# One-shot prefetch buffers for the first query-projection weights in borrowed SBUF areas

A Trainium2 kernel in raw Bass, reviewed for correctness before it was run.

## The reference

~~~python
import jax, jax.numpy as jnp
from jax import lax
import numpy as np
D_MODEL = 1024
BATCH = 1
SEQ = 512
DEPTH = 2
DEC_BATCH = 8
DEC_SEQ = 1
PAST_LEN = 1024
PAGE_SIZE = 128
N_EVEN = (DEPTH + 1) // 2
N_ODD = DEPTH // 2
D_CONV = D_MODEL // 2
CONV_W = 3
N_HEADS_B = 8
HEAD_DIM_B = (D_MODEL // 2) // N_HEADS_B
D_ATT = N_HEADS_B * HEAD_DIM_B
DILATED_PAIRS = ((128, 1), (512, 4), (2048, 16))
WINDOW_MAX = max(w for w, _ in DILATED_PAIRS)
ATT_BLOCK = 128
NEG_INF = -1e30
POOL_WINDOWS = (2, 4, 8, 16)
POOL_GROUP = D_MODEL // len(POOL_WINDOWS)
POOL_STATE = max(POOL_WINDOWS) - 1
PEER_HEADS = 8
PEER_QDIM = 256
PEER_HALF = PEER_QDIM // 2
N_KEYS = 128
N_EXPERTS = N_KEYS * N_KEYS
PEER_TOPK = 16
PEER_CHUNK = 256
NORM_EPS = 1e-6
kernel_name = 'hybrid_conv_dilated_pool_peer_step'
def rms_norm(x, g):
    x32 = x.astype(jnp.float32)
    r = lax.rsqrt(jnp.mean(x32 * x32, axis=-1, keepdims=True) + NORM_EPS)
    return (x32 * r).astype(x.dtype) * g
def split_projection(h, w_in):
    p = h @ w_in
    cuts = [D_CONV, 2 * D_CONV, 3 * D_CONV, 3 * D_CONV + D_ATT, 3 * D_CONV + 2 * D_ATT]
    return jnp.split(p, cuts, axis=-1)
def gated_short_conv(gate_b, u_hist, conv_w):
    T = gate_b.shape[1]
    y = conv_w[0] * u_hist[:, 0:T]
    for i in range(1, CONV_W):
        y = y + conv_w[i] * u_hist[:, i:i + T]
    return gate_b * y
def to_heads(t):
    return t.reshape(t.shape[0], t.shape[1], N_HEADS_B, HEAD_DIM_B)
def dilated_branch_prompt(q, k, v, window, dil):
    b, S, H, hd = q.shape
    n_back = window // dil
    L = S // dil
    nb = -(-L // ATT_BLOCK)
    pad_end = nb * ATT_BLOCK - L
    def residues(t):
        return t.reshape(b, L, dil, H, hd).transpose(0, 2, 1, 3, 4).reshape(b * dil, L, H, hd)
    qb = jnp.pad(residues(q), ((0, 0), (0, pad_end), (0, 0), (0, 0))).reshape(b * dil, nb, ATT_BLOCK, H, hd)
    def band(t):
        tb = jnp.pad(residues(t), ((0, 0), (ATT_BLOCK, pad_end), (0, 0), (0, 0)))
        tb = tb.reshape(b * dil, nb + 1, ATT_BLOCK, H, hd)
        return jnp.concatenate([tb[:, :-1], tb[:, 1:]], axis=2)
    kb, vb = band(k), band(v)
    s = jnp.einsum('bnqhd,bnkhd->bnhqk', qb, kb)
    qi = jnp.arange(ATT_BLOCK)[:, None]
    ki = jnp.arange(2 * ATT_BLOCK)[None, :]
    dist = qi + ATT_BLOCK - ki
    key_pos = (jnp.arange(nb) * ATT_BLOCK - ATT_BLOCK)[:, None, None] + ki[None]
    mask = ((dist >= 0) & (dist <= n_back))[None] & (key_pos >= 0)
    s = jnp.where(mask[None, :, None], s, NEG_INF)
    m = jnp.max(s, axis=-1, keepdims=True)
    p = jnp.exp(s - m)
    den = jnp.sum(p, axis=-1)
    o = jnp.einsum('bnhqk,bnkhd->bnqhd', p, vb) / den.transpose(0, 1, 3, 2)[..., None]
    lse = (m[..., 0] + jnp.log(den)).transpose(0, 1, 3, 2)
    o = o.reshape(b * dil, nb * ATT_BLOCK, H, hd)[:, :L]
    lse = lse.reshape(b * dil, nb * ATT_BLOCK, H)[:, :L]
    o = o.reshape(b, dil, L, H, hd).transpose(0, 2, 1, 3, 4).reshape(b, S, H, hd)
    lse = lse.reshape(b, dil, L, H).transpose(0, 2, 1, 3).reshape(b, S, H)
    return o, lse
def dilated_branch_sample(q, k_all, v_all, window, dil, wb):
    T = q.shape[1]
    n_back = window // dil
    idx = wb + jnp.arange(T)[:, None] - jnp.arange(n_back + 1)[None, :] * dil
    valid = idx >= 0
    idx = jnp.maximum(idx, 0)
    kg = k_all[:, idx]
    vg = v_all[:, idx]
    s = jnp.einsum('bthd,btjhd->bhtj', q, kg)
    s = jnp.where(valid[None, None], s, NEG_INF)
    m = jnp.max(s, axis=-1, keepdims=True)
    p = jnp.exp(s - m)
    den = jnp.sum(p, axis=-1)
    o = jnp.einsum('bhtj,btjhd->bthd', p, vg) / den.transpose(0, 2, 1)[..., None]
    lse = (m[..., 0] + jnp.log(den)).transpose(0, 2, 1)
    return o, lse
def combine_branches(branches):
    o = jnp.stack([br[0] for br in branches])
    lse = jnp.stack([br[1] for br in branches])
    wts = jax.nn.softmax(lse, axis=0)
    return jnp.sum(wts[..., None] * o, axis=0)
def even_mixer_prompt(h, w_in, conv_w, w_out):
    b, S, _ = h.shape
    gate_b, gate_c, xv, q, k, v = split_projection(h, w_in)
    u_hist = jnp.pad(gate_c * xv, ((0, 0), (CONV_W - 1, 0), (0, 0)))
    y_a = gated_short_conv(gate_b, u_hist, conv_w)
    q, k, v = to_heads(q), to_heads(k), to_heads(v)
    qf = q.astype(jnp.float32) * HEAD_DIM_B ** -0.5
    kf, vf = k.astype(jnp.float32), v.astype(jnp.float32)
    y_b = combine_branches([dilated_branch_prompt(qf, kf, vf, w, d) for w, d in DILATED_PAIRS])
    y_b = y_b.reshape(b, S, D_ATT).astype(h.dtype)
    out = jnp.concatenate([y_a, y_b], axis=-1) @ w_out
    wb = min(WINDOW_MAX, S)
    return out, u_hist[:, -(CONV_W - 1):], k[:, S - wb:], v[:, S - wb:]
def even_mixer_sample(h, conv_state, k_state, v_state, w_in, conv_w, w_out):
    b, T, _ = h.shape
    gate_b, gate_c, xv, q, k, v = split_projection(h, w_in)
    u_hist = jnp.concatenate([conv_state.astype(h.dtype), gate_c * xv], axis=1)
    y_a = gated_short_conv(gate_b, u_hist, conv_w)
    q, k, v = to_heads(q), to_heads(k), to_heads(v)
    wb = k_state.shape[1]
    k_all = jnp.concatenate([k_state.astype(h.dtype), k], axis=1)
    v_all = jnp.concatenate([v_state.astype(h.dtype), v], axis=1)
    qf = q.astype(jnp.float32) * HEAD_DIM_B ** -0.5
    kf, vf = k_all.astype(jnp.float32), v_all.astype(jnp.float32)
    y_b = combine_branches([dilated_branch_sample(qf, kf, vf, w, d, wb) for w, d in DILATED_PAIRS])
    y_b = y_b.reshape(b, T, D_ATT).astype(h.dtype)
    out = jnp.concatenate([y_a, y_b], axis=-1) @ w_out
    return out, u_hist[:, -(CONV_W - 1):], k_all[:, -wb:], v_all[:, -wb:]
def pool_mix(u, pool_w, pool_b, pool_scale, n_out):
    b, L, _ = u.shape
    u32 = u.astype(jnp.float32)
    csum = jnp.concatenate([jnp.zeros_like(u32[:, :1]), jnp.cumsum(u32, axis=1)], axis=1)
    rows = jnp.arange(1, L + 1, dtype=jnp.float32)
    groups = []
    for g, w in enumerate(POOL_WINDOWS):
        c = csum[:, :, g * POOL_GROUP:(g + 1) * POOL_GROUP]
        lagged = jnp.pad(c[:, :L + 1 - w], ((0, 0), (w - 1, 0), (0, 0)))
        mean = (c[:, 1:] - lagged) / jnp.minimum(rows, w)[None, :, None]
        groups.append(mean - u32[:, :, g * POOL_GROUP:(g + 1) * POOL_GROUP])
    y = jnp.stack(groups, axis=2)[:, L - n_out:].astype(u.dtype)
    y = jnp.einsum('btgc,gcd->btgd', y, pool_w) + pool_b
    return y.reshape(b, n_out, D_MODEL) * pool_scale
def peer_ffn(h, wq, subkeys, u_tab, v_tab):
    b, T, D = h.shape
    n = b * T
    chunk = min(PEER_CHUNK, n)
    n_chunks = -(-n // chunk)
    hc = jnp.pad(h.reshape(n, D), ((0, n_chunks * chunk - n), (0, 0))).reshape(n_chunks, chunk, D)
    sk = subkeys.astype(jnp.float32)
    def retrieve(hb):
        q = (hb @ wq).astype(jnp.float32).reshape(chunk, PEER_HEADS, 2, PEER_HALF)
        s = jnp.einsum('nhcd,hckd->nhck', q, sk)
        sv, si = lax.top_k(s, PEER_TOPK)
        cand = (sv[:, :, 0, :, None] + sv[:, :, 1, None, :]).reshape(chunk, PEER_HEADS, PEER_TOPK * PEER_TOPK)
        cs, ci = lax.top_k(cand, PEER_TOPK)
        i1 = jnp.take_along_axis(si[:, :, 0], ci // PEER_TOPK, axis=-1)
        i2 = jnp.take_along_axis(si[:, :, 1], ci % PEER_TOPK, axis=-1)
        expert = i1 * N_KEYS + i2
        g = jax.nn.softmax(cs, axis=-1)
        act = jax.nn.gelu(jnp.einsum('nd,nhkd->nhk', hb, u_tab[expert]).astype(jnp.float32), approximate=False)
        return jnp.einsum('nhk,nhkd->nd', (g * act).astype(hb.dtype), v_tab[expert])
    out = lax.map(retrieve, hc)
    return out.reshape(n_chunks * chunk, D)[:n].reshape(b, T, D)
def setup_inputs(seed: int = 0) -> dict:
    key = jax.random.key(seed)
    ks = jax.random.split(key, 20)
    f32 = jnp.float32
    wb = min(WINDOW_MAX, PAST_LEN)
    def nrm(k, shape, scale):
        return jax.random.normal(k, shape, f32) * scale
    return {
        'x_prompt': nrm(ks[0], (BATCH, SEQ, D_MODEL), 1.0),
        'x_sample': nrm(ks[1], (DEC_BATCH, DEC_SEQ, D_MODEL), 1.0),
        'state_conv': nrm(ks[2], (N_EVEN, DEC_BATCH, CONV_W - 1, D_CONV), 1.0),
        'state_win_k': nrm(ks[3], (N_EVEN, DEC_BATCH, wb, N_HEADS_B, HEAD_DIM_B), 1.0),
        'state_win_v': nrm(ks[4], (N_EVEN, DEC_BATCH, wb, N_HEADS_B, HEAD_DIM_B), 1.0),
        'state_pool': nrm(ks[5], (N_ODD, DEC_BATCH, POOL_STATE, D_MODEL), 1.0),
        'norm_mix': 1.0 + nrm(ks[6], (DEPTH, D_MODEL), 0.1),
        'w_in_ab': nrm(ks[7], (N_EVEN, D_MODEL, 3 * D_CONV + 3 * D_ATT), D_MODEL ** -0.5),
        'conv_w': nrm(ks[8], (N_EVEN, CONV_W, D_CONV), 0.5),
        'w_out_ab': nrm(ks[9], (N_EVEN, D_CONV + D_ATT, D_MODEL), (D_CONV + D_ATT) ** -0.5),
        'pool_w': nrm(ks[10], (N_ODD, len(POOL_WINDOWS), POOL_GROUP, POOL_GROUP), POOL_GROUP ** -0.5),
        'pool_b': nrm(ks[11], (N_ODD, len(POOL_WINDOWS), POOL_GROUP), 0.01),
        'pool_scale': 1.0 + nrm(ks[12], (N_ODD, D_MODEL), 0.1),
        'norm_ffn': 1.0 + nrm(ks[13], (DEPTH, D_MODEL), 0.1),
        'peer_wq': nrm(ks[14], (DEPTH, D_MODEL, PEER_HEADS * PEER_QDIM), D_MODEL ** -0.5),
        'peer_subkeys': nrm(ks[15], (DEPTH, PEER_HEADS, 2, N_KEYS, PEER_HALF), PEER_HALF ** -0.5),
        'peer_u': nrm(ks[16], (DEPTH, N_EXPERTS, D_MODEL), D_MODEL ** -0.5),
        'peer_v': nrm(ks[17], (DEPTH, N_EXPERTS, D_MODEL), 0.2),
        'norm_final': 1.0 + nrm(ks[18], (D_MODEL,), 0.1),
    }
def reference(x_prompt, x_sample, state_conv, state_win_k, state_win_v, state_pool,
              norm_mix, w_in_ab, conv_w, w_out_ab, pool_w, pool_b, pool_scale,
              norm_ffn, peer_wq, peer_subkeys, peer_u, peer_v, norm_final):
    xp, xs = x_prompt, x_sample
    conv_p, conv_s, wk_p, wk_s, wv_p, wv_s, pool_p, pool_s = [], [], [], [], [], [], [], []
    for l in range(DEPTH):
        hp = rms_norm(xp, norm_mix[l])
        hs = rms_norm(xs, norm_mix[l])
        if l % 2 == 0:
            e = l // 2
            op, cp, kp, vp = even_mixer_prompt(hp, w_in_ab[e], conv_w[e], w_out_ab[e])
            osm, cs, ksm, vsm = even_mixer_sample(hs, state_conv[e], state_win_k[e], state_win_v[e],
                                                  w_in_ab[e], conv_w[e], w_out_ab[e])
            conv_p.append(cp); conv_s.append(cs)
            wk_p.append(kp); wk_s.append(ksm)
            wv_p.append(vp); wv_s.append(vsm)
        else:
            o = l // 2
            op = pool_mix(hp, pool_w[o], pool_b[o], pool_scale[o], hp.shape[1])
            pool_p.append(hp[:, -POOL_STATE:])
            hcat = jnp.concatenate([state_pool[o].astype(hs.dtype), hs], axis=1)
            osm = pool_mix(hcat, pool_w[o], pool_b[o], pool_scale[o], hs.shape[1])
            pool_s.append(hcat[:, -POOL_STATE:])
        xp = xp + op
        xs = xs + osm
        xp = xp + peer_ffn(rms_norm(xp, norm_ffn[l]), peer_wq[l], peer_subkeys[l], peer_u[l], peer_v[l])
        xs = xs + peer_ffn(rms_norm(xs, norm_ffn[l]), peer_wq[l], peer_subkeys[l], peer_u[l], peer_v[l])
    y_prompt = rms_norm(xp, norm_final)
    y_sample = rms_norm(xs, norm_final)
    return (y_prompt, y_sample, jnp.stack(conv_p), jnp.stack(conv_s), jnp.stack(wk_p), jnp.stack(wk_s),
            jnp.stack(wv_p), jnp.stack(wv_s), jnp.stack(pool_p), jnp.stack(pool_s))
_drawn_inputs = setup_inputs
def setup_inputs(seed=0):
    import zlib
    import numpy as np
    out = dict(_drawn_inputs(seed))
    spreads = {}
    factors = {'pool_b': 6.141}
    for name, (base, spread) in spreads.items():
        noise = np.random.default_rng([zlib.crc32(name.encode()), seed]).standard_normal(out[name].shape)
        drawn = base * np.exp(spread * noise) if base else spread * noise
        out[name] = __import__('jax').numpy.asarray(drawn.astype(out[name].dtype))
    for name, factor in factors.items():
        out[name] = (out[name] * factor).astype(out[name].dtype)
    return out
~~~

## The kernel before

This version passed the check below.

Parts that the change does not touch are left out, as marked.

~~~python
import concourse.bass as bass
from concourse import mybir
from concourse.alu_op_type import AluOpType as ALU
from contextlib import ExitStack
import math
f32 = mybir.dt.float32
u32 = mybir.dt.uint32
i32 = mybir.dt.int32
ACT = mybir.ActivationFunctionType
AX = mybir.AxisListType
P = 128
D = 1024
KD = D // P
SEQ = 512
T = SEQ // P
B = 8
L = 2
NH = 8
HD = 64
DA = NH * HD
CA = DA // P
PAST = 1024
PH = 8
HC = 2 * PH
NK = 128
NE = NK * NK
TOP = 16
EPS = 1e-6
NEG = -1e30
LOWEST = -3.0e38
POOL_W = (2, 4, 8, 16)
NG = len(POOL_W)
GW = D // NG
PS = max(POOL_W) - 1
WC = P
NW = 2
NW_FIRST = 4
BT = T // 2
BN = BT * P
HT_N = BN + B
NB = 5
ACC_BANKS = (6, 4)
SLOTS = 8
ROW = 2 * D
DVE_LAG = 3
ADD_AT = 3
LEAD = 6
RUN = 3
RUNS = 3
COPIED = 112 * RUN * RUNS
DIAGS = 4
SETS = 4
PAIRS = TOP // 2
LOW = PH * B
OLDER, OLDEST = 96, 32
NKV = 4
NS = 2 * P + 1
TASKS = T * PH + 1
NORMS = ((1, 2, 0), (1, 2, 0), (3, 4), (3, 4), (1, 2), (1, 2), (3, 4, 0), (3, 4, 0), (1,), (2,), (3,), (4,), (0,))
FINAL = 8
GAINS = range(2, FINAL)
GROW = 32
def has_sample(l, b):
    return (l, b) in ((0, 0), (1, 1))
REPEATED = ((1, 0), (1, 1))
OUTPUTS_AT = {9: (0,), 10: (1, 2), 11: (3, 4), 12: (5,), 13: (6,), 14: (7,)}
def whole_pieces(l, b):
    out = []
    e = 4 * l + 2 * b
    def norm(e):
        if e in GAINS:
            out.append((("gain", e), 1.5))
        n = 1 if l == 0 else 0.4
        out.extend((("squares", e, j), n) for j in range(len(NORMS[e])))
        out.append((("root", e), n))
        out.extend((("normed", e, j), n) for j in range(len(NORMS[e])))
    def transposed(e):
        for j in range(BT):
# ... lines 79 to 83 left out
    if (l, b) == (0, 0):
# ... lines 85 to 101 left out
        for m in range(BT * NH + 1):
# ... lines 103 to 114 left out
            else:
# ... lines 116 to 121 left out
                if m == BT * NH:
                    out.append((("gathered",), 1))
        for c in range(KD):
            out.append((("wo", b, c), 2.8))
            if c in (4, KD - 1):
# ... lines 127 to 192 left out
EARLY = 4
# ... lines 194 to 197 left out
AHEAD = TOP // 2
HALF = TOP // 2
# ... lines 200 to 222 left out
AGENDA = agenda()
# ... lines 224 to 232 left out
CLOSING = closing()
# ... lines 234 to 242 left out
def jobs_of(piece):
    kind = piece[0]
    if kind in ("hT", "p", "v", "kn", "vn", "vs", "wo", "wt", "skT", "pp", "pps", "pl", "q", "sc"):
        return [piece]
    if kind == "small":
# ... lines 248 to 259 left out
        if m >= 1 and (m - 1) % NH == NH - 1:
            out.append(("yT", b, (m - 1) // NH))
        return out
    if kind == "qrep":
        return [piece]
    if kind in ("rep", "gain"):
        return [(kind, piece[1], half) for half in range(2)]
    if kind == "scored_sample":
        return [("ssT",)]
    if kind == "weights":
        return [("spT",)]
    return []
def all_pieces():
    return [piece for l in range(L) for b in range(2) for piece, _ in pieces(l, b)]
def chunk_list():
    return [piece for piece in all_pieces() if piece[0] in ("p", "v", "wo", "q")]
def pair_homes():
    chunks = chunk_list()
    cut = chunks.index(("q", 0, 0, 0)) // 2
    last, homes, after = {}, [], {}
    for n in range(len(chunks) // 2):
        usable = range(NW_FIRST if n < cut else NW)
        home = min(usable, key=lambda b: last.get(b, b - NW_FIRST))
        if home in last:
            after[last[home]] = n
        last[home] = n
        homes.append((home, sum(h == home for h, _ in homes)))
    return homes, after
def psum_jobs():
    names = [job for piece in all_pieces() for job in jobs_of(piece)]
    cut = names.index(("hT", 3, 0, 0))
    uses, jobs = [0] * NB, {}
    at = -1
    for i, name in enumerate(names):
        at = (at + 1) % (NB if i < cut else NB - 1)
        jobs[name] = (at, uses[at])
        uses[at] += 1
    return jobs
def build(nc, x_prompt, x_sample, state_conv, state_win_k, state_win_v, state_pool, norm_mix, w_in_ab,
          conv_w, w_out_ab, pool_w, pool_b, pool_scale, norm_ffn, peer_wq, peer_subkeys, peer_uv,
          norm_final, y_prompt, y_sample, conv_prompt, conv_sample, win_k_prompt, win_k_sample,
          win_v_prompt, win_v_sample, pool_prompt, pool_sample):
    JOBS = psum_jobs()
    ctx = ExitStack()
    with ctx:
        def sb(name, shape, dt=f32):
            return ctx.enter_context(nc.sbuf_tensor(name, shape, dt))
        def sem(name):
            return ctx.enter_context(nc.semaphore(name))
        X = sb("X", [P, T + 1, D])
        H = sb("H", [P, (T + 1) * D])
        Hv = H[:, :].rearrange("p (s d) -> p s d", d=D)
        HT = sb("HT", [P, KD, HT_N])
        SC = sb("SC", [P, T * HC * NK + 2 * NK])
        RING = sb("RING", [P, SLOTS * ROW])
        WCH = sb("WCH", [P, NW, 2, KD, WC])
        KT = sb("KT", [P, CA, SEQ])
        VN = sb("VN", [P, T, DA])
        YT = sb("YT", [P, KD, HT_N])
        SKT = sb("SKT", [P, HC, NK])
        G = sb("G", [P, D])
        ident = sb("ident", [P, P])
        COUNT = sb("COUNT", [P, T, P])
        MASKED = sb("MASKED", [P, T, P])
        POOL_CUR = sb("POOL_CUR", [P, NG, P])
        POOL_PREV = sb("POOL_PREV", [P, NG, P])
        POOL_FIRST = sb("POOL_FIRST", [P, NG, P])
        POOL_STATE_M = sb("POOL_STATE_M", [P, NG, B])
        POOL_NEW_M = sb("POOL_NEW_M", [P, NG, B])
# ... lines 329 to 336 left out
        u_last = sb("u_last", [P, CA, 2])
        pT_s = sb("pT_s", [P, KD, B])
        ss = sb("ss", [P, T + 1])
        rstd = sb("rstd", [P, T + 1])
# ... lines 341 to 345 left out
        W = sb("W", [P, 4 * 2 * NK])
# ... lines 347 to 366 left out
        rows = RING[:, :].rearrange("p (s n) -> p s n", n=ROW)
        hrep = (H[:, BT * D + D:BT * D + 2 * D], KT[:, :, :].rearrange("p c n -> p (c n)")[:, 0:D])
        KV = 2 * DA
        kv = RING[:, 0:NKV * KV].rearrange("p (a t n) -> p a t n", a=NKV, t=2)
# ... lines 371 to 379 left out
        SPT = SPT_all.rearrange("p (t n) -> p t n", t=2)[:, :, 0:B * B * NH].rearrange("p t (b n) -> p t b n", b=B)
        o += 2 * B * block_step
        wch_first = RING[:, o:o + (NW_FIRST - NW) * 2 * KD * WC].rearrange("p (w t k n) -> p w t k n", w=NW_FIRST - NW, t=2, k=KD)
        o += (NW_FIRST - NW) * 2 * KD * WC
        vT = X[:, 3:5, :].rearrange("p s d -> p (s d)")[:, 0:CA * HT_N].rearrange("p (c n) -> p c n", c=CA)
        q_s, k_s, v_s, unew, v_own = (RING[:, o + n * DA:o + (n + 1) * DA] for n in range(5))
# ... lines 386 to 408 left out
        UW = BN + 2
        o = BT * HC * NK
        uT = SC[:, o:o + CA * UW].rearrange("p (c n) -> p c n", c=CA)
        o += CA * UW
        qT = SC[:, o:o + CA * BN].rearrange("p (c n) -> p c n", c=CA)
        o += CA * BN
        Y = SC[:, o:o + 2 * DA].rearrange("p (a n) -> p a n", a=2)
        S = H[:, 3 * D:4 * D].rearrange("p (a n) -> p a n", a=2)
        PT = H[:, 4 * D:5 * D].rearrange("p (a n) -> p a n", a=2)
# ... lines 418 to 420 left out
        sc_s = YTf[:, 2 * HT_N:2 * HT_N + 4 * NK].rearrange("p (a c k) -> p a c k", a=2, c=2)
        pT = [SC[:, b * BT * HC * NK:b * BT * HC * NK + BT * D].rearrange("p (t c n) -> p t c n", t=BT, c=KD)
              for b in range(2)]
        prev_rows = YTf[:, 2 * HT_N + 4 * NK:2 * HT_N + 4 * NK + D]
        poolw = KT[:, :, :].rearrange("p c n -> p (c n)").rearrange("p (g k n) -> p g k n", g=NG, k=2)
        pscale = VN[:, 0:2, :].rearrange("p a n -> p (a n)")
        pbias = VN[:, 2:4, :].rearrange("p a n -> p (a n)")
        HTf = HT[:, :, :].rearrange("p k n -> p (k n)")
        sk_nat1 = HTf[:, 0:HC * P].rearrange("p (h d) -> p h d", h=HC)
        pstate = HTf[:, 0:D]
        SCt = SC[:, 0:T * HC * NK].rearrange("p (t h k) -> p t h k", t=T, h=HC)
        sc64 = SC[:, T * HC * NK:T * HC * NK + 2 * NK]
        dist = COUNT[:, :, :].bitcast(i32)
        tplus1 = cand[:, 0:P]
        window = cand[:, P:2 * P]
        POOL_STEPS = 8 + 5 * NG
        o += 2 * DA
        S_all = SC[:, o:o + 2 * B * NH].rearrange("p (t b h) -> p t b h", t=2, b=B)
        o += 2 * B * NH
        SP_ = SC[:, o:o + NS]
        o += NS
        assert o <= T * HC * NK
        CHUNKS = chunk_list()
        HOMES, AFTER = pair_homes()
        PSUM = ctx.enter_context(nc.psum_tensor("PSUM", [P, 8, 512], f32))
        bank_full = [sem(f"bank_full{b}") for b in range(NB)]
        bank_emptied = [sem(f"bank_emptied{b}") for b in range(NB)]
        x_loaded = sem("x_loaded")
        x2_loaded = sem("x2_loaded")
        g_loaded = sem("g_loaded")
        small_loaded = sem("small_loaded")
        sk_loaded = sem("sk_loaded")
        w_loaded = [sem(f"w_loaded{n}") for n in range(NW_FIRST)]
        kv_loaded = [sem(f"kv_loaded{n}") for n in range(NKV)]
        pool_loaded = sem("pool_loaded")
        sample_moved = [sem(f"sample_moved{n}") for n in range(2)]
        repeat_ready = sem("repeat_ready")
        own_stored = sem("own_stored")
        tail_stored = sem("tail_stored")
        state_loaded = sem("state_loaded")
        stored = sem("stored")
        pool_stored = sem("pool_stored")
        kstage_stored = [sem(f"kstage_stored{n}") for n in range(2)]
        cache_copied = [sem(f"cache_copied{n}") for n in range(2)]
        pool_consts = sem("pool_consts")
        consts = sem("consts")
        dve_chain = sem("dve_chain")
        squares_ready = sem("squares_ready")
        root_ready = sem("root_ready")
        rows_normed = sem("rows_normed")
        sel_ready = sem("sel_ready")
        own_scored = sem("own_scored")
        own_weighed = sem("own_weighed")
        max_ready = sem("max_ready")
# ... lines 475 to 498 left out
        def bank(name):
            return PSUM[:, JOBS[name][0], :]
        def wait_full(eng, name):
            b, use = JOBS[name]
            eng.wait_ge(bank_full[b], use + 1)
        def emptied(ins, name):
            ins.then_inc(bank_emptied[JOBS[name][0]], 1)
        def wait_emptied(eng, name):
            b, use = JOBS[name]
            eng.wait_ge(bank_emptied[b], use + 1)
        def task(l, i, h):
            return l * TASKS + i * PH + h
        def sample_task(l):
            return l * TASKS + T * PH
        def unit(l, n):
            return l * (T + 1) + n
        def accumulator(n):
            return ACC_BANKS[0 if n < BT or n % 2 else 1]
        def rows_by(e, n=None):
            return sum(len(slots) for slots in NORMS[:e]) + (len(NORMS[e]) if n is None else n)
        def pair_buffer(home):
            return WCH[:, home, :, :, :] if home < NW else wch_first[:, home - NW, :, :, :]
        def wait_chunk(eng, piece):
            n, which = divmod(CHUNKS.index(piece), 2)
            home, use = HOMES[n]
            eng.wait_ge(w_loaded[home], 16 * (use + 1))
            return pair_buffer(home)[:, which, :, :]
        block = ctx.enter_context(nc.Block())
        @block.sync
        def _(sp):
            stores = [0]
            def store(out, src):
                stores[0] += 16
                sp.dma_start(out, src).then_inc(stored, 16)
            def load_pair(n):
                piece = CHUNKS[2 * n]
                if piece[0] == "p":
                    src = w_in_ab[0, ("bcxqkv".index(piece[2]) * CA + piece[3]) // 2]
                elif piece[0] == "v":
                    src = w_in_ab[0, (5 * CA + piece[2]) // 2]
                elif piece[0] == "wo":
                    src = w_out_ab[0, piece[2] // 2]
                else:
                    src = peer_wq[piece[1], piece[3] // 2]
                home = HOMES[n][0]
                sp.dma_start(pair_buffer(home), src).then_inc(w_loaded[home], 16)
            def load_norm(e):
                if e:
                    sp.wait_ge(rows_normed, rows_by(e - 1))
                src = norm_final.unsqueeze(0) if e == FINAL else (norm_ffn if e % 2 else norm_mix)[e // 4:e // 4 + 1, :]
                if e in GAINS:
                    sp.dma_start(G[GROW:GROW + 1, :], src).then_inc(g_loaded, 16)
                else:
                    sp.dma_start(G[:], src.to_broadcast([P, D])).then_inc(g_loaded, 16)
            def load_kv(n):
                b, a = n % B, n % NKV
                cache = state_win_k if n < B else state_win_v
                if n >= NKV:
                    if n - NKV < B:
                        sp.wait_ge(k_scored, n - NKV + 1)
                    else:
                        sp.wait_ge(so_done, n - NKV - B + 1)
                sp.dma_start(kv[:, a, 0, :], cache[0, b, PAST - P:PAST, :]).then_inc(kv_loaded[a], 16)
                sp.dma_start(kv[0:OLDER, a, 1, :], cache[0, b, PAST - 4 * P:PAST, :].rearrange("(r s) n -> r s n", s=4)[0:OLDER, 0, :]).then_inc(kv_loaded[a], 16)
                sp.dma_start(kv[OLDER:P, a, 1, :], cache[0, b, 0:PAST - 4 * P, :].rearrange("(r s) n -> r s n", s=16)[:, 0, :]).then_inc(kv_loaded[a], 16)
            def front(piece):
                kind = piece[0]
                if piece in CHUNKS and CHUNKS.index(piece) % 2 and CHUNKS.index(piece) // 2 in AFTER:
                    wait_full(sp, piece)
                    load_pair(AFTER[CHUNKS.index(piece) // 2])
                if kind == "normed" and piece[2] == len(NORMS[piece[1]]) - 1:
                    load_norm(piece[1] + 1)
                if kind == "v" and piece[2] == CA - 1:
                    for c in range(CA):
                        wait_emptied(sp, ("v", piece[1], c))
                    for t in range(BT * piece[1], BT * piece[1] + BT):
                        store(win_v_prompt[0, t * P:(t + 1) * P, :], VN[:, t, :])
                if kind == "vn":
                    wait_emptied(sp, piece)
                    store(win_v_prompt[0, piece[2] * P:(piece[2] + 1) * P, :], VN[:, piece[2], :])
                if kind == "kn":
                    t = piece[1] * BT + piece[2]
                    wait_emptied(sp, piece)
                    sp.dma_start(win_k_prompt[0, t * P:(t + 1) * P, :], Y[:, t % 2, :]).then_inc(kstage_stored[t % 2], 16)
                if piece[0:3] == ("p", 0, "q") and piece[3] % 2 == 1:
                    load_kv(piece[3] // 2)
                if piece[0:3] == ("p", 0, "k") and piece[3] % 2 == 1:
                    load_kv(2 + piece[3] // 2)
                if piece == ("own",):
# ... lines 588 to 600 left out
                if piece == ("tails", 0):
                    wait_emptied(sp, ("kns",))
                    wait_emptied(sp, ("vs",))
                    wait_emptied(sp, ("us",))
                    for out, src in ((win_k_sample[0, :, PAST - 1, :], k_s), (win_v_sample[0, :, PAST - 1, :], v_s),
                                     (conv_sample[0, :, 1, :], unew)):
                        sp.dma_start(out, src[0:B, :]).then_inc(own_stored, 16)
                if piece == ("tails", 1):
                    wait_emptied(sp, ("utail",))
# ... lines 610 to 623 left out
                if piece == ("squares", 6, 0):
                    wait_full(sp, ("q", 1, 0, HC - 1))
                    sp.dma_start(pstate[0:B * PS, :], state_pool[0].rearrange("b j n -> (b j) n")).then_inc(state_loaded, 16)
                if piece == ("normed", 6, len(NORMS[6]) - 1):
                    sp.dma_start(pool_prompt[0, 0, :, :], Hv[P - PS:P, T, :]).then_inc(pool_stored, 16)
                    sp.dma_start(pool_sample[0, :, PS - 1, :], Hv[0:B, 0, :]).then_inc(pool_stored, 16)
# ... lines 630 to 633 left out
            load_norm(0)
            for n in range(NW_FIRST):
                load_pair(n)
            sp.dma_start(conv_rows, conv_w[0].rearrange("i (c p) -> (i c) p", p=P)).then_inc(small_loaded, 16)
            sp.dma_start(conv_st_rows, state_conv[0].rearrange("b j n -> (b j) n")).then_inc(small_loaded, 16)
# ... lines 639 to 653 left out
        def _(pool):
# ... lines 655 to 679 left out
            pace = ([("p", 0, "q", 0), ("p", 0, "q", 3), ("p", 0, "k", 2), ("p", 0, "v", 0), ("p", 0, "v", 2)]
                    + [("p", 0, kind, c) for kind in "cxb" for c in (1, 3)]
                    + [("so", 2), ("so", 5), ("so", 7), ("wo", 0, 1), ("wo", 0, 4)])
            n = 0
            for src, out in ((state_win_k, win_k_sample), (state_win_v, win_v_sample)):
                for b in range(B):
                    if pace[n][0] == "so":
# ... lines 687 to 691 left out
                    for lo, hi, q in ((0, COPIED, RUNS), (COPIED, PAST - 1, 1)):
                        to, source = (rows.rearrange("(q a r) n -> a q (r n)", q=q, r=RUN)
                                      for rows in (out[0, b, lo:hi, :], src[0, b, lo + 1:hi + 1, :]))
                        pool.dma_start(to, source).then_inc(cache_copied[n % 2], 16)
                    n += 1
            def gather(tau, k):
                use = first(tau) + k
                if use >= SLOTS:
                    pool.wait_ge(v_freed, use - SLOTS + 1)
                at = pidx[:, k:k + 1] if is_sample(tau) else idx[:, tau % SETS, k:k + 1]
                pool.indirect_dma_start(
                    rows[:, use % SLOTS, :], None, peer_uv.rearrange("l e n -> (l e) n"),
                    bass.IndirectOffsetOnAxis(ap=at, axis=0),
                ).then_inc(landed[use % SLOTS], 16)
            pool.wait_ge(ring_cleared, 1)
            for tau in range(L * TASKS):
                pool.wait_ge(idx_ready, tau + 1)
                for k in range(steps(tau)):
                    gather(tau, k)
        @block.tensor
        def _(pe):
            opened = []
            def open_bank(name):
                b, use = JOBS[name]
                assert use == sum(JOBS[other][0] == b for other in opened), name
                opened.append(name)
                if use:
                    pe.wait_ge(bank_emptied[b], use)
                return PSUM[:, b, :]
            def close_bank(ins, name):
                ins.then_inc(bank_full[JOBS[name][0]], 1)
            def transposes(name, width, pieces):
                out = open_bank(name)
                for n, src in enumerate(pieces):
                    rows, cols = src.shape
                    last = nc.tensor.transpose(out[0:cols, n * width:n * width + rows], src, ident[0:rows, 0:rows])
                close_bank(last, name)
            def chunks(row, n=4):
                return [row[:, c * P:(c + 1) * P] for c in range(n)]
            def wait_rows(l, b, e):
                for j in range(BT):
                    for half in range(2):
                        wait_emptied(pe, ("hT", e, j, half))
                if has_sample(l, b):
                    wait_emptied(pe, ("hT", e, "s", 0))
            def across(piece, opens, width, rows=HT):
                w = wait_chunk(pe, piece)
                out = open_bank(piece) if opens else bank(piece)
                for k in range(KD // 2) if opens else range(KD // 2, KD):
                    last = nc.tensor.matmul(out[:, 0:width], w[:, k, :], rows[:, k, 0:width],
                                            start=(k == 0), stop=(k == KD - 1))
                if not opens:
                    close_bank(last, piece)
            def along(piece, rows, tiles, sample):
                w = wait_chunk(pe, piece)
                out = open_bank(piece)
                for j in range(tiles + sample):
                    m = P if j < tiles else B
                    for k in range(KD):
                        last = nc.tensor.matmul(out[0:m, j * P:(j + 1) * P], rows[:, k, j * P:j * P + m], w[:, k, :],
                                                start=(k == 0), stop=(k == KD - 1))
                close_bank(last, piece)
            def scores(b, m):
                j, h = divmod(m, NH)
                t = b * BT + j
                lo = HD * (h % 2)
                out = open_bank(("s", b, m))
                close_bank(nc.tensor.matmul(out[:, 0:(t + 1) * P], qT[lo:lo + HD, h // 2, j * P:(j + 1) * P],
                                            KT[lo:lo + HD, h // 2, 0:(t + 1) * P], start=True, stop=True), ("s", b, m))
            def weighted(b, m):
                j, h = divmod(m, NH)
                t = b * BT + j
                wait_emptied(pe, ("pT", b, m))
                if h == 0 and t >= 1:
                    pe.wait_ge(y_normed, t)
                for kt in range(t + 1):
                    last = nc.tensor.matmul(PSUM[:, 5, h * HD:(h + 1) * HD], PT[:, m % 2, kt * P:(kt + 1) * P],
                                            VN[:, kt, h * HD:(h + 1) * HD], start=(kt == 0), stop=(kt == t))
                last.then_inc(y_done, 1)
                if h == NH - 1:
                    pe.wait_ge(y_normed, t + 1)
# ... lines 773 to 781 left out
            def gather_heads():
                pe.wait_ge(own_weighed, 1)
                pe.wait_ge(sy_masked, 1)
                for c in range(CA):
                    out = PSUM[:, 6, c * B:(c + 1) * B]
                    nc.tensor.matmul(out, v_own[0:B, c * P:(c + 1) * P], ident[0:B, 0:B], start=True, stop=False)
                    last = nc.tensor.matmul(out, masked[:, c * P:(c + 1) * P], by_sample, start=False, stop=True)
                last.then_inc(sy_done, 1)
            def sample_query(b):
# ... lines 791 to 793 left out
                out = open_bank(("qrep", b))
                close_bank(nc.tensor.matmul(out[:, :], sel[0:B, b, :], q_s[0:B, :], start=True, stop=True), ("qrep", b))
            def sample_scores():
                pe.wait_ge(k_scored, B)
                pe.wait_ge(own_scored, 1)
                out = open_bank(("ssT",))
                for c in range(2):
                    nc.tensor.transpose(out[0:B * NH, c * P:(c + 1) * P],
                                        S_all[:, c, :, :].rearrange("p b h -> p (b h)"), ident[:])
                close_bank(nc.tensor.matmul(out[0:B * NH, 2 * P:NS], own_column, ones[0:B, :], start=True, stop=True), ("ssT",))
            def sample_weights():
                pe.wait_ge(sprobs_ready, 1)
                out = open_bank(("spT",))
                for c in range(2):
                    nc.tensor.transpose(out[:, c * B * NH:(c + 1) * B * NH], SP_[0:B * NH, c * P:(c + 1) * P],
                                        ident[0:B * NH, 0:B * NH])
                close_bank(nc.tensor.matmul(out[0:B, 2 * B * NH:2 * B * NH + NH], by_sample, own_probs, start=True, stop=True),
                           ("spT",))
            def sample_output(b):
# ... lines 813 to 816 left out
                for c in range(2):
                    last = nc.tensor.matmul(PSUM[0:B * NH, 7, :], SPT[:, c, b, :], kv[:, n % NKV, c, :],
                                            start=(b == 0 and c == 0), stop=(b == B - 1 and c == 1))
                last.then_inc(so_done, 1)
            def pooled(b, j, half):
# ... lines 822 to 824 left out
                for c in range(4):
# ... lines 826 to 828 left out
                    o_ = out[:, c * P:(c + 1) * P]
                    last = nc.tensor.matmul(o_, Hv[:, t + 1, cols], (POOL_CUR if t else POOL_FIRST)[:, g, :],
                                            start=True, stop=(t == 0))
                    if t:
                        if (b, j) == (1, 0):
                            pe.wait_ge(prev_saved, 1)
                        last = nc.tensor.matmul(o_, before[:, cols], POOL_PREV[:, g, :], start=False, stop=True)
                close_bank(last, ("pp", b, j, half))
            def pooled_sample():
# ... lines 838 to 875 left out
            def front(piece):
# ... lines 877 to 956 left out
                if kind == "wt":
                    b, j, half = piece[1:]
                    for c in range(4 * half, 4 * half + 4):
                        wait_emptied(pe, ("wo", b, c))
                    at, n = (BN, B) if j == "s" else (j * P, P)
                    transposes(piece, P, [HT[:, c, at:at + n] for c in range(4 * half, 4 * half + 4)])
# ... lines 963 to 996 left out
            def accumulate(n, tau, k, out_n, opens, closes):
                use = first(tau) + k
                pe.wait_ge(diag_ready, use + 1)
                for half in range(2):
                    last = nc.tensor.matmul(PSUM[0:out_n, accumulator(n) + half, :], diag[:, use % DIAGS, 0:out_n],
# ... lines 1002 to 1036 left out
        def _(act):
            def copy_out(name, out, src, scale=1.0):
                wait_full(act, name)
                emptied(nc.scalar.activation(out, src, ACT.Copy, scale=scale), name)
            def wide(name, n=4, width=P):
                return bank(name)[:, 0:n * width].rearrange("p (c n) -> p c n", c=n)
            def two_tiles(piece, n=P):
# ... lines 1044 to 1140 left out
            def diagonal(tau, k):
# ... lines 1142 to 1145 left out
                if k == 0:
                    act.wait_ge(weights_ready, tau + 1)
                act.wait_ge(dot_done, use + 1)
                chain(nc.scalar.activation(act_h[:, st, column], dots[:, st, column], ACT.Gelu))
                chain(nc.scalar.activation(gate[:, st, column], act_h[:, st, column], ACT.Copy, scale=weight))
                if use >= DIAGS:
                    act.wait_ge(v_freed, use - DIAGS + 1)
                nc.scalar.activation(diag[:, use % DIAGS, 0:n], selector, ACT.Copy,
                                     scale=gate[:, st, column]).then_inc(diag_ready, 1)
# ... lines 1155 to 1174 left out
        def _(dve):
# ... lines 1176 to 1180 left out
            V = nc.vector
# ... lines 1182 to 1354 left out
            def sample_maximum():
                R = B * NH
# ... lines 1357 to 1359 left out
            def sample_probs():
                R = B * NH
# ... lines 1362 to 1368 left out
            def sample_weights():
                R = B * NH
# ... lines 1371 to 1384 left out
            def sample_gathered():
                dve.wait_ge(sy_done, 1)
                V.tensor_copy(YT[:, CA:2 * CA, BN:HT_N],
                              PSUM[:, 6, 0:CA * B].rearrange("p (c b) -> p c b", c=CA)).then_inc(sy_moved, 1)
            def projected(b, j, half):
# ... lines 1390 to 1403 left out
                dve.wait_ge(pool_loaded, 48)
                step(V.tensor_tensor(out, out, pbias[0:n, cols], ALU.add))
                step(V.tensor_tensor(out, out, pscale[0:n, cols], ALU.mult))
                emptied(V.tensor_tensor(X[0:n, s, cols], out, X[0:n, s, cols], ALU.add), piece)
                wait_emptied(dve, piece)
            def key_scores(l, b, hc):
                piece = ("sc", l, b, hc)
                h = hc // 2
                wait_full(dve, piece)
                last = V.tensor_copy(SCt[:, b * BT:(b + 1) * BT, hc, :],
                                     bank(piece)[:, 0:BN].rearrange("p (t k) -> p t k", t=BT))
                if has_sample(l, b):
                    if h >= 2 or l:
                        dve.wait_ge(sample_moved[h % 2], 32 * (PH // 2 * l + h // 2))
                    last = V.tensor_copy(sc_s[0:B, h % 2, hc % 2, :], bank(piece)[0:B, BN:BN + NK])
                emptied(last, piece)
            def front(piece):
                kind = piece[0]
                if kind == "squares":
                    if piece[1:] == (2, 0):
                        dve.wait_ge(x2_loaded, 16 * BT)
                    if piece[1:] == (3, 0):
                        dve.wait_ge(tail_stored, 16)
                    if piece[1:] == (7, 0):
                        dve.wait_ge(pool_stored, 32)
                    if piece[1] >= FINAL:
                        dve.wait_ge(acc_added, unit(1, piece[1] - FINAL) + 1)
                    squares(*piece[1:])
                if kind == "normed":
                    normed_rows(*piece[1:])
                if kind == "small":
                    conv_consts()
                    attention_consts()
                if piece[0:2] == ("wo", 0) and piece[2] < NG:
                    pool_matrix(piece[2])
                if kind == "own":
                    own_score()
                if kind == "p" and piece[2] == "x":
                    conv_input(piece[1], piece[3])
                if kind == "p" and piece[2] == "b":
                    convolved(piece[1], piece[3])
                if kind == "attend":
                    attend(*piece[1:])
# ... lines 1447 to 1471 left out
                if kind == "sc":
                    key_scores(*piece[1:])
            def search(part, src, st, offset, paired):
                sums = cand.rearrange("p (a b) -> p a b", a=TOP)
                sc = src.rearrange("p (c k) -> p c k", c=2)
                if part == 0:
                    step(V.max(sv[:, 0, 0:8], sc[:, 0, :]))
                if part == 1:
                    step(V.max_index(si[:, 0, 0:8], sv[:, 0, 0:8], sc[:, 0, :]))
                    step(V.match_replace(scw[:, 0, :], sv[:, 0, 0:8], sc[:, 0, :], LOWEST))
                if part == 2:
                    step(V.max(sv[:, 0, 8:16], scw[:, 0, :]))
                    step(V.max_index(si[:, 0, 8:16], sv[:, 0, 8:16], scw[:, 0, :]))
                if part == 3:
                    step(V.max(sv[:, 1, 0:8], sc[:, 1, :]))
                    step(V.max_index(si[:, 1, 0:8], sv[:, 1, 0:8], sc[:, 1, :]))
                if part == 4:
                    step(V.match_replace(scw[:, 1, :], sv[:, 1, 0:8], sc[:, 1, :], LOWEST))
                    step(V.max(sv[:, 1, 8:16], scw[:, 1, :]))
                if part == 5:
                    step(V.max_index(si[:, 1, 8:16], sv[:, 1, 8:16], scw[:, 1, :]))
                    step(V.tensor_tensor(sums, sv[:, 0, :].unsqueeze(2).to_broadcast([P, TOP, TOP]),
                                         sv[:, 1, :].unsqueeze(1).to_broadcast([P, TOP, TOP]), ALU.add))
                if part == 6:
                    step(V.max(cs[:, st, 0:8], cand))
                    step(V.max_index(ci[:, 0:8], cs[:, st, 0:8], cand))
                if part == 7:
                    step(V.match_replace(candw, cs[:, st, 0:8], cand, LOWEST))
                    step(V.max(cs[:, st, 8:16], candw))
                if part == 8:
                    V.tensor_scalar(ncs[:, st:st + 1], cs[:, st, 0:1], -1.0, None, ALU.mult).then_inc(cs_ready, 1)
                    step(V.max_index(ci[:, 8:16], cs[:, st, 8:16], candw))
                if part == 9:
                    step(V.tensor_scalar(cij[:, 0, :], ci[:], 4, None, ALU.logical_shift_right))
                    step(V.tensor_scalar(cij[:, 1, :], ci[:], TOP - 1, None, ALU.bitwise_and))
                    step(V.tensor_copy(cijf[:], cij[:]))
                if part == 10:
                    step(V.tensor_copy(sif[:], si[:]))
                    step(V.tensor_tensor(onehot[:], cijf[:].unsqueeze(3).to_broadcast([P, 2, TOP, TOP]),
# ... lines 1511 to 1522 left out
            def product(tau, row, k):
                use = first(tau) + k
                u = rows[:, use % SLOTS, 0:D]
                dve.wait_ge(landed[use % SLOTS], 16 * (use // SLOTS + 1))
                V.tensor_tensor_reduce(out=u, in0=u, in1=row, scale=1.0, scalar=0.0, op0=ALU.mult, op1=ALU.add,
                                       accum_out=dots[:, tau % SETS, k:k + 1]).then_inc(dot_done, 1)
# ... lines 1529 to 1551 left out
            NT = 2 * NK
# ... lines 1553 to 1612 left out
_INS = ["x_prompt", "x_sample", "state_conv", "state_win_k", "state_win_v", "state_pool", "norm_mix", "w_in_ab",
        "conv_w", "w_out_ab", "pool_w", "pool_b", "pool_scale", "norm_ffn", "peer_wq", "peer_subkeys", "peer_uv",
        "norm_final"]
_OUTS = [("y_prompt", (1, SEQ, D)), ("y_sample", (B, 1, D)), ("conv_prompt", (1, 1, 2, DA)),
# ... lines 1617 to 1619 left out
def kernel(**inputs):
# ... lines 1621 to 1625 left out
    for name in _INS:
# ... lines 1627 to 1639 left out
        args.append(nc.dram_tensor(f"in_{name}", a.shape, mybir.dt.from_np(a.dtype), kind="ExternalInput").ap())
    for name, shape in _OUTS:
        args.append(nc.dram_tensor(f"out_{name}", shape, f32, kind="ExternalOutput").ap())
# ... lines 1643 to 1651 left out
~~~

## The change

After the early phase, the ring goes back to the expert gather and only two weight-pair buffers remain for the query projection of layer 0, first half. The change adds four more pair buffers, each used once, in space that is idle at that moment: the upper half of `SC`, two rows of `H`, and the halves of `VN` and `KT` that belong to the second half of the prompt. All four are loaded when the first output-projection chunk has finished, so the tensor engine finds these weights in place. One pair is split over `VN` and `KT`, and the vector engine holds back its next write to the borrowed `H` rows until the weights there have been used.

~~~diff
--- before.py
+++ after.py
@@ -34,8 +34,10 @@
 PS = max(POOL_W) - 1
 WC = P
 NW = 2
 NW_FIRST = 4
+NW_ONCE = 4
+ONCE_AT = ("wo", 0, 0)
 BT = T // 2
 BN = BT * P
 HT_N = BN + B
 NB = 5
@@ -277,8 +279,12 @@
     chunks = chunk_list()
     cut = chunks.index(("q", 0, 0, 0)) // 2
     last, homes, after = {}, [], {}
     for n in range(len(chunks) // 2):
+        once = n - cut - NW
+        if 0 <= once < NW_ONCE:
+            homes.append((NW_FIRST + once, 1))
+            continue
         usable = range(NW_FIRST if n < cut else NW)
         home = min(usable, key=lambda b: last.get(b, b - NW_FIRST))
         if home in last:
             after[last[home]] = n
@@ -449,9 +455,9 @@
         x2_loaded = sem("x2_loaded")
         g_loaded = sem("g_loaded")
         small_loaded = sem("small_loaded")
         sk_loaded = sem("sk_loaded")
-        w_loaded = [sem(f"w_loaded{n}") for n in range(NW_FIRST)]
+        w_loaded = [sem(f"w_loaded{n}") for n in range(NW_FIRST + NW_ONCE)]
         kv_loaded = [sem(f"kv_loaded{n}") for n in range(NKV)]
         pool_loaded = sem("pool_loaded")
         sample_moved = [sem(f"sample_moved{n}") for n in range(2)]
         repeat_ready = sem("repeat_ready")
@@ -516,14 +522,29 @@
             return ACC_BANKS[0 if n < BT or n % 2 else 1]
         def rows_by(e, n=None):
             return sum(len(slots) for slots in NORMS[:e]) + (len(NORMS[e]) if n is None else n)
         def pair_buffer(home):
-            return WCH[:, home, :, :, :] if home < NW else wch_first[:, home - NW, :, :, :]
+            once = home - NW_FIRST
+            if home < NW:
+                return WCH[:, home, :, :, :]
+            if home < NW_FIRST:
+                return wch_first[:, home - NW, :, :, :]
+            area = H[:, 3 * D:5 * D] if once == 2 else SC[:, (2 + once) * 2 * D:(3 + once) * 2 * D]
+            return area.rearrange("p (t k n) -> p t k n", t=2, k=KD)
+        def split_chunk(which):
+            return VN[:, BT:T, :].rearrange("p a (b n) -> p a b n", n=WC) if which == 0 else \
+                KT[:, :, BN:SEQ].rearrange("p c (b n) -> p c b n", n=WC)
+        def chunk_column(home, which, k):
+            if home == NW_FIRST + 3:
+                part = split_chunk(which)
+                per = KD // part.shape[1]
+                return part[:, k // per, k % per, :]
+            return pair_buffer(home)[:, which, k, :]
         def wait_chunk(eng, piece):
             n, which = divmod(CHUNKS.index(piece), 2)
             home, use = HOMES[n]
-            eng.wait_ge(w_loaded[home], 16 * (use + 1))
-            return pair_buffer(home)[:, which, :, :]
+            eng.wait_ge(w_loaded[home], 16 * (use + 1) if home < NW_FIRST + 3 else 32)
+            return [chunk_column(home, which, k) for k in range(KD)]
         block = ctx.enter_context(nc.Block())
         @block.sync
         def _(sp):
             stores = [0]
@@ -540,9 +561,15 @@
                     src = w_out_ab[0, piece[2] // 2]
                 else:
                     src = peer_wq[piece[1], piece[3] // 2]
                 home = HOMES[n][0]
-                sp.dma_start(pair_buffer(home), src).then_inc(w_loaded[home], 16)
+                if home == NW_FIRST + 3:
+                    for which in range(2):
+                        part = split_chunk(which)
+                        sp.dma_start(part, src[:, which, :, :].rearrange("p (a b) n -> p a b n", a=part.shape[1])
+                                     ).then_inc(w_loaded[home], 16)
+                else:
+                    sp.dma_start(pair_buffer(home), src).then_inc(w_loaded[home], 16)
             def load_norm(e):
                 if e:
                     sp.wait_ge(rows_normed, rows_by(e - 1))
                 src = norm_final.unsqueeze(0) if e == FINAL else (norm_ffn if e % 2 else norm_mix)[e // 4:e // 4 + 1, :]
@@ -562,8 +589,13 @@
                 sp.dma_start(kv[0:OLDER, a, 1, :], cache[0, b, PAST - 4 * P:PAST, :].rearrange("(r s) n -> r s n", s=4)[0:OLDER, 0, :]).then_inc(kv_loaded[a], 16)
                 sp.dma_start(kv[OLDER:P, a, 1, :], cache[0, b, 0:PAST - 4 * P, :].rearrange("(r s) n -> r s n", s=16)[:, 0, :]).then_inc(kv_loaded[a], 16)
             def front(piece):
                 kind = piece[0]
+                if piece == ONCE_AT:
+                    wait_full(sp, piece)
+                    for n in range(len(HOMES)):
+                        if HOMES[n][0] >= NW_FIRST:
+                            load_pair(n)
                 if piece in CHUNKS and CHUNKS.index(piece) % 2 and CHUNKS.index(piece) // 2 in AFTER:
                     wait_full(sp, piece)
                     load_pair(AFTER[CHUNKS.index(piece) // 2])
                 if kind == "normed" and piece[2] == len(NORMS[piece[1]]) - 1:
@@ -737,9 +769,9 @@
             def across(piece, opens, width, rows=HT):
                 w = wait_chunk(pe, piece)
                 out = open_bank(piece) if opens else bank(piece)
                 for k in range(KD // 2) if opens else range(KD // 2, KD):
-                    last = nc.tensor.matmul(out[:, 0:width], w[:, k, :], rows[:, k, 0:width],
+                    last = nc.tensor.matmul(out[:, 0:width], w[k], rows[:, k, 0:width],
                                             start=(k == 0), stop=(k == KD - 1))
                 if not opens:
                     close_bank(last, piece)
             def along(piece, rows, tiles, sample):
@@ -747,9 +779,9 @@
                 out = open_bank(piece)
                 for j in range(tiles + sample):
                     m = P if j < tiles else B
                     for k in range(KD):
-                        last = nc.tensor.matmul(out[0:m, j * P:(j + 1) * P], rows[:, k, j * P:j * P + m], w[:, k, :],
+                        last = nc.tensor.matmul(out[0:m, j * P:(j + 1) * P], rows[:, k, j * P:j * P + m], w[k],
                                                 start=(k == 0), stop=(k == KD - 1))
                 close_bank(last, piece)
             def scores(b, m):
                 j, h = divmod(m, NH)
@@ -1421,8 +1453,9 @@
                 kind = piece[0]
                 if kind == "squares":
                     if piece[1:] == (2, 0):
                         dve.wait_ge(x2_loaded, 16 * BT)
+                        wait_full(dve, ("q", 0, 0, 2 * (NW + 2) + 1))
                     if piece[1:] == (3, 0):
                         dve.wait_ge(tail_stored, 16)
                     if piece[1:] == (7, 0):
                         dve.wait_ge(pool_stored, 32)
~~~

## The check

The check is the build for the chip, then a run in the instruction-level simulator with its race detector on. The run must end, and the outputs must be finite and agree with the reference within bounds. The ways it can end:

A. it passes
B. a data race: two accesses to the same memory (SBUF, PSUM or DRAM) that nothing orders, a PSUM bank conflict among them
C. a semaphore race: a wait that different increments can meet, or an increment or clear that is not ordered with a wait and can change what the wait sees
D. deadlock or hang: instructions wait on each other for ever, whether the build finds the cycle, the simulator stops, or the run times out
E. NaN or inf turns up in an output or on the way
F. wrong values: finite, but they differ from the reference by more than the check allows
G. a read of memory that was never written or still holds another tile's data, or an access out of bounds
H. the build refuses the kernel: no space, an operand or instruction that the hardware rules do not allow, or a check of the builder such as low-precision accumulation
I. the chip stops the program with an error

## The review, before the run

**Semaphore counts on the new homes (least trusted).** In `pair_homes`, `use` is the zero-based count of earlier uses of a home: `homes.append((home, sum(h == home for h, _ in homes)))`. The first use gets 0, and `wait_chunk` asks for `16 * (use + 1)`, which is 16.

The new branch writes `homes.append((NW_FIRST + once, 1))`. For homes 4, 5 and 6, `wait_chunk` takes the branch `16 * (use + 1) if home < NW_FIRST + 3`, so it waits for 32.

Increments per home:
- `load_pair` does one `sp.dma_start(pair_buffer(home), src).then_inc(w_loaded[home], 16)` for homes 4 to 6, which gives 16.
- Home 7 issues two DMAs of 16, which gives 32 and matches its `else 32`.

A second load of homes 4 to 6 would be needed, so every visible caller was checked:
- The opening `for n in range(NW_FIRST): load_pair(n)` covers pairs 0 to 3, in homes 0 to 3.
- The `AFTER` path never names these pairs, because the branch `continue`s before touching `last` or `after`.
- The `ONCE_AT` loop visits each `n` once, and `("wo", 0, 0)` occurs once in the piece list.
- `("wo", 0, 0)` is an even chunk, so it does not also enter the `% 2` branch.

So `w_loaded[4]`, `w_loaded[5]` and `w_loaded[6]` end at 16 while the tensor engine waits for 32. The Trainium skill's "DMA: Bandwidth & Descriptors" page says a DMA's completion is the full 16, so nothing adds the rest.

**Where it stops.** `once = n - cut - NW` is 0 at pair `cut + 2`, which is `("q", 0, 0, 4)`. Chunks 0 to 3 run from homes 0 and 1. The tensor engine then blocks at chunk 4. `("q", 0, 0, 9)` never fills, so the new vector wait before `squares` (2, 0) blocks too, and the later scores, tasks and gathers starve.

**Borrowed areas at load time.** The loads wait for `wait_full(sp, ("wo", 0, 0))`.
- `SC[4D:8D]` covers `uT`, `qT`, `Y`, `S_all` and `SP_` (4096 to 7561). The first half's convolution and attention and the sample's attention feed `YT`, which this chunk reads, so their uses come earlier. The waits on the `Y` stores lie in parts not shown.
- `H[3D:5D]` holds `S` and `PT`, whose last readers precede this chunk on the tensor queue. The `hrep` view of it belongs to layer 0's sample task, which comes later.
- `VN[:, 2:4]` and `KT[:, :, 256:512]` belong to the second half and are unwritten by it so far.

**Reuse after the weights.** `H` rows 3 and 4 are next written by norm 2. That is guarded by `wait_full(dve, ("q", 0, 0, 2 * (NW + 2) + 1))`, chunk 9, the second of pair `once == 2`. `qT`, `VN` and `KT` are rewritten from banks that the tensor engine fills after all chunks of q(0, 0), and so is `uT` but for its first two columns, which the vector engine writes behind its wait on chunk 9.

**Remaining homes.** Pairs `cut + 6` and `cut + 7` take homes 0 and 1 after pairs `cut` and `cut + 1`. Their use counts still come from actual entries for those homes, so they are right.

**Shapes.** `split_chunk(0)` is [128, 2, 4, 128] and `split_chunk(1)` is [128, 4, 2, 128]. `per` is 4 and 2, and the source is split by the same `a`, so column `k` lands where `chunk_column` reads it. The other areas hold 2·8·128 = 2048 elements, exactly 2D.

**Numerics.** The product and accumulation order are unchanged.

Chances: A 2%, B 4%, C 1%, D 89%, E 0.5%, F 1%, G 1%, H 1%, I 0.5%.
Forecast: D.

## The result

The version deadlocked.

~~~text
DeadlockException: Deadlock detected!
simulate(): machine quiescent with 12 timeline(s) still parked — deadlock:
  core 0 I-10874: parked on SemWait { wait: SyncWait { sync_type: semaphore, id: 104, ant_name: Some("bank_full4"), wait_mode: sem_ge_imm, wait_value: Some(23), wait_reg: None }, receive_overhead_ns: 8 }
  core 0 I-10876: parked on DeviceAcquire { device: Engine { engine: Activation, component: WAIT_STAGE }, role: OTHER, parts: DeviceParts { mask: 65535, mode: 0 } }
  core 0 I-19409: parked on SemWait { wait: SyncWait { sync_type: semaphore, id: 101, ant_name: Some("bank_full1"), wait_mode: sem_ge_imm, wait_value: Some(24), wait_reg: None }, receive_overhead_ns: 7 }
  core 0 I-19411: parked on DeviceAcquire { device: Engine { engine: DVE, component: WAIT_STAGE }, role: OTHER, parts: DeviceParts { mask: 65535, mode: 0 } }
  core 0 I-19413: parked on DeviceAcquire { device: Engine { engine: DVE, component: WAIT_STAGE }, role: OTHER, parts: DeviceParts { mask: 65535, mode: 0 } }
  core 0 I-19414: parked on DeviceAcquire { device: Engine { engine: DVE, component: WAIT_STAGE }, role: OTHER, parts: DeviceParts { mask: 65535, mode: 0 } }
  core 0 I-19416: parked on DeviceAcquire { device: Engine { engine: DVE, component: WAIT_STAGE }, role: OTHER, parts: DeviceParts { mask: 65535, mode: 0 } }
  core 0 I-19418: parked on DeviceAcquire { device: Engine { engine: DVE, component: WAIT_STAGE }, role: OTHER, parts: DeviceParts { mask: 65535, mode: 0 } }
  core 0 I-194: parked on SemWait { wait: SyncWait { sync_type: semaphore, id: 108, ant_name: Some("bank_emptied3"), wait_mode: sem_ge_imm, wait_value: Some(24), wait_reg: None }, receive_overhead_ns: 0 }
  core 0 I-25890: parked on DeviceAcquire { device: Engine { engine: DVE, component: WAIT_STAGE }, role: OTHER, parts: DeviceParts { mask: 65535, mode: 0 } }
  core 0 I-518: parked on SemWait { wait: SyncWait { sync_type: semaphore, id: 173, ant_name: Some("v_freed"), wait_mode: sem_ge_imm, wait_value: Some(1), wait_reg: None }, receive_overhead_ns: 8 }
  core 0 I-5578: parked on SemWait { wait: SyncWait { sync_type: semaphore, id: 119, ant_name: Some("w_loaded4"), wait_mode: sem_ge_imm, wait_value: Some(32), wait_reg: None }, receive_overhead_ns: 12 }
  Core 0: PE is stuck at I-5578 (EventSemaphore, just before kernel.py:773): w_loaded4 (Sem119) is 16 and must be >= 32. Everything found on this core that adds to it has run; SP I-172 (DMACopy, kernel.py:571) is the last in program order.
[cut]
~~~

## The repair

A later version passed the same check. Against the failing version:

~~~diff
--- before.py
+++ after.py
@@ -276,19 +276,19 @@
 def chunk_list():
     return [piece for piece in all_pieces() if piece[0] in ("p", "v", "wo", "q")]
 def pair_homes():
     chunks = chunk_list()
     cut = chunks.index(("q", 0, 0, 0)) // 2
     last, homes, after = {}, [], {}
     for n in range(len(chunks) // 2):
         once = n - cut - NW
         if 0 <= once < NW_ONCE:
-            homes.append((NW_FIRST + once, 1))
+            homes.append((NW_FIRST + once, 0))
             continue
         usable = range(NW_FIRST if n < cut else NW)
         home = min(usable, key=lambda b: last.get(b, b - NW_FIRST))
         if home in last:
             after[last[home]] = n
         last[home] = n
         homes.append((home, sum(h == home for h, _ in homes)))
     return homes, after
 def psum_jobs():
~~~

## Why

**The fault.** In `pair_homes` the second field of a home is a zero-based use number. The ordinary path shows this: `homes.append((home, sum(h == home for h, _ in homes)))` gives 0 to the first user of a buffer. The new path gives every one-shot buffer the number 1: `homes.append((NW_FIRST + once, 1))`.

`wait_chunk` turns that number into a threshold: `eng.wait_ge(w_loaded[home], 16 * (use + 1) if home < NW_FIRST + 3 else 32)`. For homes 4, 5 and 6 this is 16 · 2 = 32. On the other side, `load_pair` issues one transfer for each of these homes, `sp.dma_start(pair_buffer(home), src).then_inc(w_loaded[home], 16)`. The `ONCE_AT` loop calls it once per pair, and `AFTER` never names these pairs because of the `continue`. Supply is 16 and demand is 32. Home 7 is the exception: two DMAs of 16 meet its literal 32.

**Order of events.** In code order the loads come first. SP reaches `if piece == ONCE_AT:`, waits for `("wo", 0, 0)` and issues all four pairs. Later on the tensor queue, chunks 0 to 3 of the query projection use homes 0 and 1. The next pair, `cut + NW`, is `("q", 0, 0, 4)` and `("q", 0, 0, 5)` in home 4.

The waiter is PE at its first `wait_chunk` on that home. There is no holder: no instruction remains that could raise the semaphore. So this is an unsatisfiable wait and not a circle of engines.

The tool says the same: "w_loaded4 (Sem119) is 16 and must be >= 32. Everything found on this core that adds to it has run". By the hunk headers, `kernel.py:773` is the matmul in `across`, and `kernel.py:571` is the single-DMA branch of `load_pair`.

The other parked lines fit as consequences. The `bank_full4` and `bank_full1` waits need banks that PE would fill. A wait for `v_freed` of at least 1 fits the pool's ninth gather, `use - SLOTS + 1` with `use` 8, so the first task's indices had apparently been found before the stop.

**The repair.** The single line `homes.append((NW_FIRST + once, 0))` makes the threshold 16 · 1 = 16 for homes 4 to 6, which is exactly what one load delivers. This is a cure. The wait still demands the complete increment of the one DMA that adds to that buffer's semaphore, so no ordering is given up, and the repaired version passed with the race detector on. Home 7 also gets the number 0, but `wait_chunk` does not use the number there, so nothing changes for it.

The borrowed areas, the split over `VN` and `KT`, and the added `wait_full(dve, ("q", 0, 0, 2 * (NW + 2) + 1))` were left as they were and have nothing to do with the fault.

**Not settled.** The run stopped at home 4, so no run shows homes 5 and 6 blocking; the same arithmetic says they would. The bank numbers of the jobs cannot be counted from the code shown, so it stays open which pieces the scalar engine, the vector engine and SP were parked on, and whether the vector engine had reached the new wait.

## On a chip

A chip would hang too: PE would wait for 32 on a semaphore that ends at 16. This rests on the code's counts, on the Trainium skill's "DMA: Bandwidth & Descriptors" page, by which a finished DMA with a completion increment of 16 leaves 16 and nothing more, and on "Debugging Trainium Hangs", which lists unsatisfiable semaphore waits as a cause of hangs. No chip run is shown.

## The review in hindsight

The review was right, in letter and in cause. What decided it was setting the two uses of one number side by side: the ordinary path counts earlier uses from 0, the new one writes `1`, and `wait_chunk` multiplies `use + 1` by 16. It then went through every visible caller of `load_pair` to rule out a second load, which turned a suspicion into a count of 16 against 32. It also cleared home 7 separately, where 32 is correct.

Its prediction of the stopping place, chunk 4 on the tensor engine, agrees with the tool's `w_loaded4`.

One side remark went further than the run shows. The review says the new vector wait before `squares` (2, 0) "blocks too". The listing shows a wait for `bank_full1` to reach 24, and the code shown does not settle whether that is this wait or an earlier one on the same engine. The forecast does not depend on it.

## What to carry to other kernels

When a change adds entries by hand to a table that other code fills by counting, check the base of the count: here 0 meant the first use, and a 1 asked for a second load that never came. For each new semaphore, add up every increment over the whole run and compare it with the largest value any wait demands. Where one buffer of a group is filled by two DMAs and the others by one, work out the threshold for each buffer separately.
